# A change to a kernel

A Trainium2 kernel in raw Bass. Each change is traced through the code before it is run; then its result is given, and at the end why.

## The inputs

From the reference program:

~~~python
D_MODEL = 2048
BATCH = 1
SEQ = 256
DEPTH = 1
N_MEM = 256
NORM_EPS = 1e-6
SSD_WIDTH = D_MODEL // 2
SSD_HEAD_DIM = 64
SSD_HEADS = SSD_WIDTH // SSD_HEAD_DIM
SSD_GROUPS = 2
SSD_HEADS_PER_GROUP = SSD_HEADS // SSD_GROUPS
SSD_STATE = 128
SSD_CONV = 4
SSD_CHUNK = 128
SSD_CONV_DIM = SSD_WIDTH + 2 * SSD_GROUPS * SSD_STATE
SSD_IN = SSD_WIDTH + SSD_CONV_DIM + SSD_HEADS
RWKV_WIDTH = D_MODEL - SSD_WIDTH
RWKV_HEAD_DIM = 64
RWKV_HEADS = RWKV_WIDTH // RWKV_HEAD_DIM
RWKV_DECAY_RANK = 96
RWKV_AAA_RANK = 96
RWKV_GATE_RANK = 256
RWKV_IN = 3 * RWKV_WIDTH + RWKV_DECAY_RANK + RWKV_AAA_RANK + RWKV_GATE_RANK
RWKV_LN_EPS = 64e-5
MIX_WIDTH = SSD_WIDTH + RWKV_WIDTH
D_IN = SSD_IN + RWKV_IN
XATTN_HEADS = 4
XATTN_HEAD_DIM = D_MODEL // XATTN_HEADS
D_FF = 4 * D_MODEL
N_Q_HEADS = 16
N_KV_HEADS = 2
HEAD_DIM = 64
Q_PER_KV = N_Q_HEADS // N_KV_HEADS
WINDOW = 128
BLOCK = 128
ATTN_WIDTH = N_Q_HEADS * HEAD_DIM
KV_WIDTH = N_KV_HEADS * HEAD_DIM
SSM_GROUP = 16
def setup_inputs(seed=0):
    out = dict(first_inputs(seed))
    for name, value in second_inputs(seed + 1).items():
        if name != "x":
            out[name + "_2"] = value
    return out
def setup_inputs(seed=0):
    import zlib
    import numpy as np
    out = dict(_drawn_inputs(seed))
    spreads = {}
    factors = {'ssd_conv_b': 5.883,
     'ssd_norm_g': 4.377,
     'rwkv_w2': 6.392,
     'rwkv_a0': 3.647,
     'rwkv_k_k': 4.021,
     'rwkv_k_a': 2.707,
     'rwkv_ln_w': 7.649,
     'rwkv_ln_b': 8.0,
     'norm_x_g': 8.0,
     'norm_mem_g': 8.0,
     'norm_ffn_g': 2.973,
     'attn_norm_g_2': 6.805,
     'b_in_2': 4.392,
     'attn_sinks_2': 17.051,
     'ssm_a_re_2': 64.0,
     'ssm_a_im_2': 30.192,
     'ssm_log_dt_2': 37.48,
     'ssm_b_re_2': 41.376,
     'ssm_b_im_2': 46.216,
     'ssm_c_re_2': 42.456,
     'ssm_c_im_2': 42.584,
     'b_glu_2': 8.0,
     'ffn_norm_g_2': 3.642,
     'conv_b_2': 5.382,
     'final_norm_g_2': 7.755}
    for name, (base, spread) in spreads.items():
        noise = np.random.default_rng([zlib.crc32(name.encode()), seed]).standard_normal(out[name].shape)
        drawn = base * np.exp(spread * noise) if base else spread * noise
        out[name] = __import__('jax').numpy.asarray(drawn.astype(out[name].dtype))
    for name, factor in factors.items():
        out[name] = (out[name] * factor).astype(out[name].dtype)
    return out
~~~

## The kernel

This version passes the check below. Parts that the changes do not touch are left out, as marked.

~~~python
from contextlib import ExitStack
from dataclasses import dataclass
import numpy as np
import concourse.bass as bass
from concourse import mybir
F32 = mybir.dt.float32
F32R = mybir.dt.float32r
I32 = mybir.dt.int32
ACT = mybir.ActivationFunctionType
ALU = mybir.AluOpType
AX = mybir.AxisListType
P = 128
T = 256
D = 2048
KT = D // P
# ... lines 16 to 22 left out
CK = 4
RING = 4
RW = 1024 // P
R0, K0, V0, PG0, PW0, PA0 = 0, RW, 2 * RW, 3 * RW, 3 * RW + 2, 3 * RW + 3
# ... lines 27 to 33 left out
DT_ROW = RANK
NH = 16
Q = 128
NCH = T // Q
# ... lines 38 to 40 left out
XH, XD = 4, 512
# ... lines 42 to 53 left out
for _i, _n in enumerate(["ident", "upper", "upper_in", "lower", "ones", "half_ones", "blocks", "sel"]
                        + [f"lev{k}" for k in range(LEVEL, LEVELS - 1)] + ["dist", "dist_b"]
                        + ["back"] + [f"back{k}" for k in range(1, RW)]):
    CONST_COLS[_n] = _i * P
def constants():
    i, j = np.arange(P)[:, None], np.arange(P)[None, :]
    lev = [((i >> (k + 1)) == (j >> (k + 1))) & (((j >> k) & 1) == 1) & (((i >> k) & 1) == 0)
           for k in range(LEVEL, LEVELS - 1)]
    dist = (i + P - np.arange(2 * P)[None, :]).astype(np.float32)
# ... lines 63 to 69 stand in the diff
    def __init__(self):
        self.at, self.n = {}, 0
# ... lines 72 to 140 left out
class Stream:
    def __init__(self, nc, stack, dram):
        self.nc, self.dram = nc, dram
        def sb(name, shape, dt=F32):
            return stack.enter_context(nc.sbuf_tensor(name, shape, dt))
        def sem(name):
            return stack.enter_context(nc.semaphore(name))
# ... lines 148 to 155 left out
        self.sq = sb("sq", [P, 2, T])
        self.eps = sb("eps", [P, 8])
# ... lines 158 to 161 left out
        self.acc = stack.enter_context(nc.psum_tensor("acc", [P, 4, 512], F32))
        self.work = stack.enter_context(nc.psum_tensor("work", [P, 4, 512], F32))
# ... lines 164 to 184 left out
    def const(self, name, n=P):
        return self.consts[:, CONST_COLS[name]:CONST_COLS[name] + n]
    def par(self, name, i=None, n=1):
        at, cols = PARAMS.at[name]
        if i is None:
            return self.prm[:, at:at + cols]
        return self.prm[:, at + i:at + i + n] if isinstance(i, int) else self.prm[:, bass.ds(i + at, n)]
# ... lines 192 to 195 left out
    def ring(self, stack, tag, parts=True, raw=None):
        nc = self.nc
        def sb(name, shape, dt=F32):
            return stack.enter_context(nc.sbuf_tensor(name + tag, shape, dt))
        place = sb("raw", [P, RING, CK * UNIT])
        self.raw = place if raw is None else raw
        room = sb("ring_room", [P, (PART_AT - ACT_AT) // 4])
        self.hi = sb("hi", [P, RING, CK * UNIT], F32R)
# ... lines 204 to 240 left out
    def sp(self, eng, ph, skip=0):
# ... lines 242 to 248 left out
        slot = (ph.base["c"] + n) % RING
# ... lines 250 to 256 left out
    def act(self, eng, phs, aside=None, emit=None, at=None, last=None, finish=True, beside=None, along=None):
# ... lines 258 to 289 left out
    def act_split(self, eng, ph, v, j, emit=None, squares=None):
# ... lines 291 to 300 left out
        slot = (c0 + n) % RING
# ... lines 302 to 355 left out
    def dve(self, eng, phs, aside=None, at=None, emit=None, last=None, finish=True, beside=None, along=None):
# ... lines 357 to 387 left out
        slot = (ph.base["c"] + n) % RING
# ... lines 389 to 399 left out
        def link(ins):
            steps[0] += 1
            ins.then_inc(self.s_link, 1)
            eng.wait_ge(self.s_link, v * k.links + (b["links"] + steps[0]))
# ... lines 404 to 505 left out
    def pool_finish(self, eng, ph, v, s):
# ... lines 507 to 509 left out
        eng.wait_ge(self.s_fin, v + (b["fin"] + 1))
# ... lines 511 to 524 left out
        eng.tensor_tensor(out[:, :, 1, :], self.th[:, s], out[:, :, 0, :].bitcast(F32),
                          ALU.subtract).then_inc(self.s_pool, 1)
    def pe(self, eng, phs, beside=None, along=None):
# ... lines 528 to 537 left out
    def unit(self, eng, ph, v, j, beside=None):
# ... lines 539 to 543 left out
        for k in range(ph.nc):
# ... lines 545 to 547 left out
            slot = (b["c"] + n) % RING
# ... lines 549 to 556 left out
            for t in range(2):
                out = self.acc[:, s, t * T:(t + 1) * T]
                for q in range(CK):
                    kt = CK * k + q
# ... lines 561 to 602 left out
    def sem(name):
        taken.append(nc.alloc_semaphore(name=name))
        return taken[-1]
    return sem
class Link:
    def __init__(self, eng, s):
        self.eng, self.s, self.n = eng, s, 0
    def __call__(self, ins):
        self.n += 1
        ins.then_inc(self.s, 1)
        self.eng.wait_ge(self.s, self.n)
def over(ap, n):
# ... lines 615 to 620 stand in the diff
        (self.tw, self.dec, self.icl, self.sg, self.ig, self.cs, self.ex, self.kraw, self.scanned, self.ksq, self.nsum,
         self.nroot, self.ninv, self.nback, self.kkn, self.bon, self.bsum, self.ls, self.ps) = (sem(n) for n in (
# ... lines 623 to 625 left out
        self.decays = b["f2"][:].rearrange("p a q -> p (a q)")[:, 0:2048]
        self.vts = low[:].rearrange("p a n -> p (a n)")
        self.slot = lambda i: s.work[:, i // 2, (i % 2) * T:(i % 2 + 1) * T]
        self.link = None
    def step(self, ph, v):
        return v if ph is self.conv else self.conv.units + v if ph is self.z else -1
    def pe(self, eng, ph, v):
        n, s, u, low = self.step(ph, v), self.s, self.u, self.low
        if n == 2:
            eng.wait_ge(s.s_root, self.rw.norm)
            eng.wait_ge(self.lw, 32)
            eng.wait_ge(self.tw, 1)
            for j in range(RW):
                eng.matmul(self.slot(j), low[:, 0, j * P:(j + 1) * P], self.b["tanh"][:], start=True,
                           stop=True).then_inc(self.dec, 1)
        elif n == 3:
            for j in range(RW):
                eng.wait_ge(self.sg, j // 2 + 1)
                eng.matmul(self.slot(j), low[:, 1, j * P:(j + 1) * P], u[:, PA0, :], start=True,
                           stop=True).then_inc(self.icl, 1)
# ... lines 646 to 659 stand in the diff
            eng.wait_ge(self.bon, 1)
            eng.wait_ge(self.kkn, 1)
            for q in range(4):
                eng.matmul(s.work[:, q, :], s.const("half_ones"), self.vts[:, 512 * q:512 * q + 512], start=True,
                           stop=True).then_inc(self.bsum, 1)
    def act(self, eng, ph, v):
        n, s, u, b = self.step(ph, v), self.s, self.u, self.b
        f1, f2 = b["f1"], b["f2"]
        if n == 1:
            eng.wait_ge(s.s_evac, self.rw.base["evac"] + self.rw.units)
            eng.activation(b["tanh"][:], u[:, PW0, :], ACT.Tanh).then_inc(self.tw, 1)
# ... lines 671 to 676 left out
        elif n == 3:
            for j in range(RW):
                eng.wait_ge(self.icl, 2 * (j // 2) + 2)
                ins = eng.activation(b["bb"][:, j, :], self.slot(j), ACT.Sigmoid, bias=s.par("a0", j))
            ins.then_inc(self.ig, 1)
            eng.activation(u[:, PG0:PG0 + 2, :], u[:, PG0:PG0 + 2, :], ACT.Sigmoid)
        elif n == 4:
            eng.wait_ge(self.kraw, 1)
            eng.wait_ge(self.scanned, 1)
# ... lines 686 to 692 stand in the diff
            eng.wait_ge(self.ps, 1)
            eng.activation(f1[:], f1[:], ACT.Exp, scale=-E_HALF)
            eng.activation(b["sfac"][:], b["karg"][:], ACT.Exp, scale=-E_HALF).then_inc(self.ex, 1)
    def dve(self, eng, ph, v):
        n, s, u, b = self.step(ph, v), self.s, self.u, self.b
        f1, f2, kk, bb, mid, karg, nrm = (b[t] for t in ("f1", "f2", "kk", "bb", "mid", "karg", "nrm"))
        k = u[:, K0:K0 + RW, :].rearrange("p a t -> p (a t)")
        kkf, bbf = (t[:].rearrange("p a t -> p (a t)") for t in (kk, bb))
# ... lines 701 to 715 left out
        elif n == 5:
            eng.wait_ge(self.scanned, 1)
            f4 = f1[:].rearrange("p (j c) q -> p j c q", c=2)
# ... lines 719 to 723 left out
        elif n == 6:
            eng.wait_ge(self.nroot, 1)
            self.link(eng.tensor_scalar(nrm[:], nrm[:], 1e-12, None, ALU.max))
            eng.reciprocal(nrm[:], nrm[:]).then_inc(self.ninv, 1)
# ... lines 728 to 732 left out
        elif n == 7:
            self.link(eng.scalar_tensor_tensor(out=k, in0=self.vts, scalar=1.0, in1=k, op0=ALU.add, op1=ALU.mult))
            for j in range(RW):
                ins = eng.scalar_tensor_tensor(out=self.vts[:, j * T:(j + 1) * T], in0=u[:, R0 + j, :],
                                               scalar=s.par("r_k", j), in1=u[:, K0 + j, :],
                                               op0=ALU.mult, op1=ALU.mult)
            ins.then_inc(self.bon, 1)
# ... lines 740 to 746 stand in the diff
            eng.wait_ge(self.ex, 1)
            eng.wait_ge(self.bon, 1)
            eng.tensor_tensor(chunks(bbf), chunks(bbf), f2[:, :, 1:Q + 1], ALU.mult)
            eng.tensor_tensor(chunks(k), chunks(k), f2[:, :, 1:Q + 1], ALU.mult)
def rwkv_prepare(nc, dram, s, u, b, low, lw):
    with ExitStack() as st:
        sem = semaphores(nc, st)
        dpk, tpk = (alloc(nc, st, n, [P, 32 * 32]) for n in ("dpk", "tpk"))
        xs = alloc(nc, st, "xs", [P, 32, 16])
        tmp = alloc(nc, st, "tmp16", [P, 2, 16, 16])
        f1, kk, bb, kr, vt, bt, kt, xpk, zpk = (b[n] for n in ("f1", "kk", "bb", "kr", "vt", "bt", "kt", "xpk", "zpk"))
# ... lines 758 to 766 stand in the diff
            bank = (s.work, s.acc)[c][:, 2 * hh:2 * hh + 2, :].rearrange("p b n -> p (b n)")
            bank = bank.rearrange("p (g t n) -> p g t n", t=2, n=P)
            packed = dpk[:].rearrange("p (q g h t) -> p h g t q", g=8, h=2, t=2)[:, hh, 4 * c:4 * c + 4]
            for at in range(0, P, 32):
# ... lines 771 to 776 stand in the diff
                eng.wait_ge(xsr, 1)
# ... lines 778 to 796 stand in the diff
                                             bb[rows(hh), j, c * Q:(c + 1) * Q], kr[rows(hh), j, c, 0, :],
                                             start=True, stop=True)
                    ins.then_inc(scd, 1)
                eng.wait_ge(evd, 2)
                eng.wait_ge(eva, 2)
                for i, src in enumerate((bb, u[:, K0:K0 + RW, :])):
                    for j in range(RW):
# ... lines 804 to 833 stand in the diff
                    ins = eng.transpose(tpk[:, 496 * h:496 * h + 512], dpk[:, 512 * h:512 * h + 512])
                    link(ins)
                low_part = tpk[:].rearrange("p (k i j) -> p k i j", k=2, j=32)
                x4 = xs[:].rearrange("p (k i) c -> p k i c", k=2)
                eng.wait_ge(xsr, 2)
# ... lines 839 to 852 left out
def rwkv_chunks(nc, dram, s, u, b, low, lw):
    FIRST = 4
    NL = LEVELS - FIRST
    with ExitStack() as st:
        sem = semaphores(nc, st)
# ... lines 858 to 863 left out
        flat = b["f1"][:].rearrange("p a q -> p (a q)")
        sp = flat[:, 0:RW * P].rearrange("p (j h n) -> p j h n", h=2, n=64)
        xms = xm0, xm1
        bb, kr, vt, bt, kt, sfac, xpk, zpk = (b[n] for n in ("bb", "kr", "vt", "bt", "kt", "sfac", "xpk", "zpk"))
# ... lines 868 to 881 left out
        def block_diagonal(eng, out, packed, it):
# ... lines 883 to 885 left out
                                        mine[rows(p)].unsqueeze(2).to_broadcast([64, 4, 4, 16]),
                                        own("blocks", p).rearrange("p h (b c) -> p h b c", c=16), ALU.mult)
# ... lines 888 to 896 stand in the diff
                    for gi in range(2):
                        it = 2 * m + gi
                        at_least(eng, ur, it - 1)
                        block_diagonal(eng, zm[:, gi, :, top], zpk, it).then_inc(zi, 1)
                    for q in range(FIRST, LEVELS - 1):
                        for gi in range(2):
                            it = 2 * m + gi
                            n = NL * 2 * m + 2 * (q - FIRST) + gi
                            if q == FIRST:
                                eng.wait_ge(ma, it + 1)
                            at_least(eng, pr, n - 1)
                            for p in range(2):
                                ins = eng.tensor_tensor(lt[rows(p), gi], ab[rows(p), gi, :, 0, rows(p)],
                                                        own(f"lev{q}", p), ALU.mult)
                            ins.then_inc(ltr, 1)
            @block.vector
            def _(eng):
# ... lines 914 to 919 left out
                for m in range(4):
# ... lines 921 to 930 left out
                    for q in range(FIRST, LEVELS):
                        for gi in range(2):
# ... lines 933 to 940 left out
                            if q < LEVELS - 1:
                                eng.wait_ge(qx, (NL - 1) * 2 * m + 2 * (q - FIRST) + gi + 1)
                                eng.tensor_tensor(quad(xm[:, gi]), quad(xm[:, gi]), paired(bk, 2 - side(q), 0),
                                                  ALU.subtract).then_inc(xr, 1)
# ... lines 945 to 967 left out
            def _(eng):
                for m in range(4):
                    for q in range(FIRST, LEVELS):
                        for gi in range(2):
# ... lines 972 to 974 left out
                            if q < LEVELS - 1:
                                eng.activation(quad(pm[:, gi]), paired(banks[gi], side(q), 0), ACT.Copy).then_inc(pc, 1)
                            else:
                                eng.activation(pm[end, gi], banks[gi][end, 1, 0:256].rearrange("p (h q) -> p h q", h=4),
                                               ACT.Copy).then_inc(pc, 1)
                            if q == LEVELS - 1:
                                eng.wait_ge(rr, it + 1)
                                at_least(eng, ur, it - 1)
                                eng.activation(rh[:, gi], banks[gi][:, 0, 0:256], ACT.Copy,
                                               scale=-1.0).then_inc(rc, 1)
                    for gi in range(2):
# ... lines 986 to 988 left out
                        eng.activation(us[:, gi].rearrange("p (h a n) -> p a h n", a=2, h=2), paired(banks[gi], 0, 256),
                                       ACT.Copy).then_inc(uc, 1)
                    for gi in range(2):
# ... lines 992 to 994 left out
                        eng.activation(u[:, R0 + 2 * g:R0 + 2 * g + 2, c * Q:(c + 1) * Q],
                                       banks[gi][:, 1, 0:256].rearrange("p (a q) -> p a q", a=2),
                                       ACT.Copy).then_inc(yc, 1)
            @block.tensor
            def _(eng):
# ... lines 1000 to 1068 left out
                for m in range(4):
# ... lines 1070 to 1097 left out
                    for gi in range(2):
# ... lines 1099 to 1109 left out
                        if c == 0:
                            for j, hh, h in heads(it):
                                hd = 2 * j + hh
                                out = banks[gi][64 * hh:64 * hh + 64, 2, 64 * (h % 2):64 * (h % 2) + 64]
                                cols = slice(64 * hd, 64 * hd + 64)
# ... lines 1115 to 1138 stand in the diff
            def _(eng):
# ... lines 1140 to 1211 stand in the diff
    return raw
def rwkv(nc, dram, s, u, low, lw, b, scratch):
    wr = s.phase("w_out_r", "w_out_r", 8, 2, 2, s.a0[:, 8:16], "acc")
    with scratch, ExitStack() as early:
        b.update({n: alloc(nc, early, n, shape) for n, shape in (
            ("kr", [P, RW, NCH, 2, Q]), ("vt", [P, NCH, 1024]), ("bt", [P, 1024]), ("kt", [P, 1024]),
# ... lines 1218 to 1224 stand in the diff
    def __init__(self, nc, st, s, u, sem, wr):
        dtt, da, ax, ex, rz, z2, pl = (alloc(nc, st, n, [P, NCH, NH]) for n in (
# ... lines 1227 to 1229 left out
        self.s, self.wr = s, wr
        xdt = u[:, 2 * RW:3 * RW, :].rearrange("p a t -> p (a t)").rearrange("p (c n) -> p c n", c=NCH)
# ... lines 1232 to 1237 left out
        inv = alloc(nc, st, "inv", [P, 2, T])
# ... lines 1239 to 1241 left out
        (dtr, lk, axr, exr, ear, dar, decs, decr, xtr, xdr, bcr, bck, str_, stc, dmr, sgr, ecr, elr, mmr, cxr,
         yr, yd, sqr, smr, inr, outr, hir, pk) = (sem(n) for n in (
# ... lines 1244 to 1248 left out
        self.low = sem("ssd_low")
        flat = lambda t: t.rearrange("p a t -> p (a t)")
# ... lines 1251 to 1268 left out
        def segment(eng, it):
# ... lines 1270 to 1282 left out
            eng.matmul(segments[gi], s.const("lower"), rhs, start=True, stop=True).then_inc(sgr, 1)
        def tensor(eng, n):
# ... lines 1285 to 1297 left out
            elif n == 2:
                eng.wait_ge(dar, 1)
                eng.matmul(s.work[:, 3, 0:NH], s.const("lower"), da[:, 0, :], start=True, stop=True).then_inc(decs, 1)
# ... lines 1301 to 1321 left out
        def scalar(eng):
            eng.activation(ea[:], s.par("a_log"), ACT.Exp).then_inc(ear, 1)
# ... lines 1324 to 1326 left out
            eng.activation(ex[:], ax[:], ACT.Exp, scale=-1.0).then_inc(exr, 1)
            eng.wait_ge(bcr, 1)
            eng.activation(flat(btok[:]), s.work[:, 2, 0:2 * P], ACT.Copy).then_inc(bck, 1)
# ... lines 1330 to 1351 left out
            for g in range(2):
                eng.wait_ge(smr, g + 1)
                eng.activation(inv[:, g, :], sums[g], ACT.Sqrt, scale=1.0 / 512,
                               bias=s.eps[:, 0:1]).then_inc(inr, 1)
# ... lines 1356 to 1365 left out
        def vector(eng):
# ... lines 1367 to 1372 left out
            raw = s.work[:, 0, 0:2 * P].rearrange("p (c n) -> p c n", c=NCH)[:, :, DT_ROW:DT_ROW + NH]
# ... lines 1374 to 1460 left out
        self.dram, self.s, self.scan = dram, s, scan
        self.flat = vx[:].rearrange("p a n -> p (a n)")
        self.mem = self.flat.rearrange("p (a t) -> p a t", t=T)
        self.sq, self.root, self.rstd = kx, kx[:, 1, :], kx[:, 2, :]
# ... lines 1465 to 1518 left out
    scale = XD ** -0.5
    mx, sm = stats[:, 0:8], stats[:, 8:16]
    (scd, mxd, exd, nrd, trd, cpd, pvd, hid, lod, lk) = (sem(n) for n in (
        "scores", "maxima", "exps", "probs_normed", "probs_turned", "probs_copied", "outputs",
        "outputs_high", "outputs_low", "vector_link_x"))
    bank = lambda i: (s.work if i < 4 else s.acc)[:, i % 4, :]
    raw = qx[:].rearrange("p (r a) t -> p r (a t)", r=RING)
    with nc.Block() as block:
        @block.sync
        def _(eng):
            eng.wait_ge(scd, 8)
            s.prefetch(eng, fo, raw)
# ... lines 1531 to 1559 left out
        def _(eng):
            for i in range(8):
                eng.wait_ge(mxd, i + 1)
                eng.activation(pe_[:, i, :], bank(i)[:, 0:T], ACT.Exp, bias=mx[:, i:i + 1], scale=scale,
                               accum_out=sm[:, i:i + 1]).then_inc(exd, 1)
            for h in range(XH):
                eng.wait_ge(trd, h + 1)
                eng.activation(pt[:, h].rearrange("p m q -> p (m q)"), bank(h), ACT.Copy).then_inc(cpd, 1)
            for n in range(8):
                eng.wait_ge(pvd, n + 1)
                eng.activation(a1[:, 2 * n:2 * n + 2, 0, :], bank(4 + n % 4).rearrange("p (a t) -> p a t", a=2),
                               ACT.Copy).then_inc(hid, 1)
        @block.vector
        def _(eng):
            link = Link(eng, lk)
            for i in range(8):
                eng.wait_ge(scd, i + 1)
                link(eng.tensor_reduce(mx[:, i:i + 1], bank(i)[:, 0:T], AX.X, ALU.max))
                eng.tensor_scalar(mx[:, i:i + 1], mx[:, i:i + 1], -scale, None, ALU.mult).then_inc(mxd, 1)
            for i in range(8):
                eng.wait_ge(exd, i + 1)
                link(eng.reciprocal(sm[:, i:i + 1], sm[:, i:i + 1]))
                eng.tensor_scalar(pe_[:, i, :], pe_[:, i, :], sm[:, i:i + 1], None, ALU.mult).then_inc(nrd, 1)
            for n in range(8):
                eng.wait_ge(hid, n + 1)
                eng.tensor_tensor(a1[:, 2 * n:2 * n + 2, 1, :], bank(4 + n % 4).rearrange("p (a t) -> p a t", a=2),
                                  a1[:, 2 * n:2 * n + 2, 0, :].bitcast(F32), ALU.subtract).then_inc(lod, 1)
# ... lines 1587 to 1589 left out
        def _(eng):
            for ph in phs:
                s.sp(eng, ph)
        @block.scalar
        def _(eng):
            s.act(eng, phs)
        @block.vector
        def _(eng):
            s.dve(eng, phs)
        @block.gpsimd
        def _(eng):
            s.pool(eng, phs)
        @block.tensor
        def _(eng):
            s.pe(eng, phs)
def attentions(nc, dram, s, u, wr, raw):
    with ExitStack() as st:
        sem = semaphores(nc, st)
# ... lines 1608 to 1627 left out
                    def _(eng):
                        s.sp(eng, wr, skip=RING)
                        for c in range(8):
                            s.load(eng, ws, c, c)
                            if c >= 4:
                                memory.sp(eng, c - 4)
                        s.sp(eng, ws, skip=8)
                        for ph in phs[1:]:
                            s.sp(eng, ph)
                    @block.scalar
                    def _(eng):
                        scan.scalar(eng)
                        s.act(eng, phs, beside=(q, memory.act))
                    @block.vector
                    def _(eng):
                        scan.vector(eng)
                        s.dve(eng, phs, last=wr, beside=(q, memory.dve))
                    @block.gpsimd
                    def _(eng):
                        scan.pool(eng)
                        s.pool(eng, [ws])
                        memory.pool(eng)
                    @block.tensor
                    def _(eng):
                        for n in range(wr.units):
                            s.unit(eng, wr, n, n, beside=scan.tensor)
                        s.pe(eng, phs, beside=(q, memory.pe))
# ... lines 1655 to 1681 left out
        for kt in range(KT):
# ... lines 1683 to 1717 left out
        eng.scalar_tensor_tensor(out=s.x[:, kt, :], in0=s.x[:, kt, :], scalar=s.par(g, kt), in1=self.first,
                                 op0=ALU.mult, op1=ALU.mult)
class StateTables:
    def __init__(self, nc, dram, s, stack, states, sem):
        self.dram, self.s, self.states = dram, s, states
# ... lines 1723 to 1758 left out
        link = self.link = Link(eng, self.links)
# ... lines 1760 to 1780 left out
        link, em, sqs, s = self.link, self.em, self.sqs, self.s
# ... lines 1782 to 1813 left out
        link, em, w1, w2 = self.link, self.em, self.w1, self.w2
# ... lines 1815 to 2059 left out
        cols = slice(hs[0], hs[-1] + 1)
        sinks = self.s.par("sinks")[:, cols]
        mxs, link = self.mxs[:, n, cols], self.link
# ... lines 2063 to 2069 left out
        cols = slice(hs[0], hs[-1] + 1)
        sm, link = self.sm[:, n, cols], self.link
# ... lines 2072 to 2089 left out
        self.dram, self.s, self.ua, self.pa, self.gates, self.branch, self.window = (
            dram, s, ua, pa, gates, branch, window)
# ... lines 2092 to 2184 left out
        eng.scalar_tensor_tensor(out=self.ua[:, S2 + q, :], in0=self.ua[:, S2 + q, :], scalar=self.s.par("d2", q),
                                 in1=self.ybank(q), op0=ALU.mult, op1=ALU.add).then_inc(self.mixed, 1)
    def dve(self, eng, previous):
        s, gates = self.s, self.gates
        link = Link(eng, self.lk)
# ... lines 2190 to 2205 left out
        for _ in range(self.LEAD):
# ... lines 2207 to 2242 left out
def feed_forwards(nc, dram, s, a1, fo, raw, out_dram, states):
    with ExitStack() as st:
        sem = semaphores(nc, st)
# ... lines 2246 to 2279 left out
        w0, raw = 4 * GA2 // 2, 6
# ... lines 2281 to 2290 left out
        g2 = s.phase("glu_v", "glu", 2, 1, 4, s.a0, "glu_val", out=s.a0, t0=4, src=gl, w0=2)
        bb = s.phase("br_attn", "br_attn", 2, 2, 2, ah, "br_attn", out=ub, t0=12, w0=12)
# ... lines 2293 to 2295 left out
        for q, t0 in enumerate((0, KT, 2 * KT)):
            n = min(KT, FT2 - t0)
            gate = s.phase("gate", "up_gate", n // 2, 4, 2, s.a0, "gate", out=ub, g="c2", g0=3 * t0, p0=t0,
# ... lines 2299 to 2312 left out
        with nc.Block() as block:
            @block.sync
            def _(eng):
# ... lines 2316 to 2336 left out
            def _(eng):
                s.act(eng, ffn + [pa], aside=tables.act_waves, at=ffn[1], finish=False, beside=(fo, steps))
                for c in range(pw.units * pw.nc):
                    s.act_chunk(eng, pw, c // 4, c // 4, c % 4)
                    window.act(eng, c)
                for v in range(ps.units):
                    s.act_split(eng, ps, v, v)
                    if 2 * v < raw:
                        eng.wait_ge(s.s_free, pw.base["u"] + 2 * v + 2)
                        for i in range(4 * v, 4 * v + 4):
                            eng.activation(ub[:, i, :], ub[:, i, :], ACT.Sigmoid, bias=s.par("b_in", GA2 + i))
                    if v:
                        s.act_finish(eng, ps, v - 1, (ps.base["u"] + v - 1) % 2)
                s.act(eng, [ba], last=ps, finish=False)
                s.act(eng, phs, aside=space.act_last, at=bc, last=ba, beside=(down, closing.act_table))
                closing.act(eng)
            @block.vector
            def _(eng):
# ... lines 2355 to 2371 left out
            def _(eng):
                eng.tensor_tensor(s.gg[:], s.par("final1_g"), s.par("norm2_g"), ALU.mult)
                tables.pool_angles(eng)
                s.pool(eng, ffn[0:2])
                tables.pool_factors(eng)
                tables.pool_tables(eng, 0)
                s.pool(eng, ffn[2:6])
                tables.pool_tables(eng, 1)
                s.pool(eng, ffn[6:])
                tables.stores_done(eng)
                window.pool(eng)
                s.pool(eng, phs)
            @block.tensor
            def _(eng):
                s.pe(eng, ffn + [pa])
                for v in range(pw.units):
                    s.unit(eng, pw, v, v, beside=window.pe)
                for v in range(ps.units):
                    s.unit(eng, ps, v, v, beside=space.pe)
                for v in range(ba.units):
                    s.unit(eng, ba, v, v, beside=lambda eng, c: space.pe(eng, ps.units * ps.nc + c))
                space.outputs(eng, 3)
                s.pe(eng, phs)
                closing.pe(eng)
def build(nc, dram, out_dram):
    with ExitStack() as whole:
        s = Stream(nc, whole, dram)
        s_load = [whole.enter_context(nc.semaphore(f"inputs_loaded{i}")) for i in range(4)]
        s_const = whole.enter_context(nc.semaphore("constants_loaded"))
        s_prm = whole.enter_context(nc.semaphore("parameters_loaded"))
        s_zero = whole.enter_context(nc.semaphore("pads_zeroed"))
        u, wr, raw = mixers(nc, dram, s, s_load, s_prm, s_const, s_zero)
        states = nc.dram_tensor("state_tables", (4, P, S5_COLS), F32, kind="Internal").ap()
        a1, fo, raw = attentions(nc, dram, s, u, wr, raw)
        feed_forwards(nc, dram, s, a1, fo, raw, out_dram, states)
def alloc(nc, stack, name, shape, dt=F32):
    return stack.enter_context(nc.sbuf_tensor(name, shape, dt))
# ... lines 2409 to 2412 left out
def mixers(nc, dram, s, s_load, s_prm, s_const, s_zero):
    with ExitStack() as st:
        u = alloc(nc, st, "u", [P, U_TILES, T])
        low = alloc(nc, st, "low", [P, 2, 1024])
        sem = semaphores(nc, st)
        lw = sem("low_rank_loaded")
        b = {n: alloc(nc, st, n, shape) for n, shape in (
# ... lines 2420 to 2426 stand in the diff
            s.ring(rg, "_in")
            def loaded(eng, pv):
                if pv % 2 == 0:
                    eng.wait_ge(s_load[pv // 2], 16)
            emit = s.phase("emit", "", KT // 2, 0, 2, None, "emit", out=s.a0, g="norm_mix_g", src=loaded,
                           squares=u[:, 2 * KT:3 * KT, :])
# ... lines 2433 to 2438 left out
            mix = MixStart(s, u, low, lw, b, rw, conv, z, sem)
            with nc.Block() as block:
                @block.sync
                def _(eng):
                    n = KT * T // 4
                    flat = s.x[:].rearrange("p a b -> p (a b)")
                    eng.dma_start(s.prm[:], dram["prm"]).then_inc(s_prm, 16)
                    for c in range(RING):
                        eng.dma_start(flat[:, c * n:(c + 1) * n], dram["x"][:, c * n:(c + 1) * n]).then_inc(s_load[c], 16)
                        s.load(eng, rw, c, c)
                    eng.dma_start(s.consts[:], dram["consts"]).then_inc(s_const, 16)
                    s.sp(eng, rw, skip=RING)
                    eng.dma_start(low[:, 0, :], dram["w2"]).then_inc(lw, 16)
                    eng.dma_start(low[:, 1, :], dram["a2"]).then_inc(lw, 16)
                    s.sp(eng, conv)
                    s.sp(eng, z)
                @block.scalar
                def _(eng):
                    eng.wait_ge(s_zero, 1)
                    eng.activation(s.eps[:, 2:3], s.eps[:, 0:1], ACT.Copy)
                    eng.wait_ge(s_prm, 16)
                    s.act(eng, phs, emit=emit, along=mix.act)
                @block.vector
                def _(eng):
                    zero_pads(eng, s, s_zero)
                    eng.wait_ge(s_zero, 1)
                    eng.wait_ge(s_prm, 16)
                    s.dve(eng, phs, emit=emit, along=mix.dve)
                @block.tensor
                def _(eng):
                    s.pe(eng, phs, along=mix.pe)
        wr, raw = rwkv(nc, dram, s, u, low, lw, b, scratch)
    return u, wr, raw
def tiled(a):
    rows, cols = a.shape
# ... lines 2474 to 2486 left out
    def cols(a, b):
        return w[:, a:b]
# ... lines 2489 to 2555 left out
def kernel(**inputs):
# ... lines 2557 to 2560 left out
    dram = {n: nc.dram_tensor("in_" + n, a.shape, F32, kind="ExternalInput").ap() for n, a in arrays.items()}
# ... lines 2562 to 2566 left out
~~~

## The check

Each version is built for the chip and then run in the instruction-level simulator with its race detector on. The run must end, and the outputs must be finite and agree with the reference within bounds. A version can fail by a data race, a semaphore race, a deadlock, NaN or inf, wrong values, a read of memory that it has not written, or a refusal by the build. The simulator fills memory that was never written with NaN and refuses most reads of bytes that still belong to an earlier tile.

## Change 1, to the kernel above

~~~diff
--- before.py
+++ after.py
@@ -63,7 +63,7 @@
     dist = np.where((dist >= 0) & (dist < P), dist, 1e32)
     parts = [i == j, i < j, i <= j, i > j, i >= 0 * j, (i // 64) == (j // 64), (i // 16) == (j // 16),
              (j % 16) == 2 * (j // 16) + i // 64] + lev
-    back = [i == 2 * k + j // 64 for k in range(RW)]
+    back = [i % 32 == 2 * k + j // 64 for k in range(RW)]
     square = lambda m: np.asarray(m, np.float32) * np.ones((P, P), np.float32)
     return np.concatenate([square(m) for m in parts] + [dist.astype(np.float32)] + [square(m) for m in back], axis=1)
 class Params:
@@ -615,6 +615,14 @@
     return ap.unsqueeze(1).to_broadcast([ap.shape[0], n, ap.shape[1]])
 def spread(ap, n):
     return ap.unsqueeze(2).to_broadcast([ap.shape[0], ap.shape[1], n])
+def head_rows(j):
+    return slice(32 * (j % 4), 32 * (j % 4) + 32)
+def head_slot(psum, j):
+    return psum[:, j % 4, (j // 4) * T:(j // 4 + 1) * T]
+def head_sums(s, j):
+    return s.const("sel")[:, 16 * (j // 4):16 * (j // 4) + 32]
+def head_back(s, j):
+    return s.const("back", RW * P)[head_rows(j), (j // 4) * P:(j // 4 + 1) * P]
 class MixStart:
     def __init__(self, s, u, low, lw, b, rw, conv, z, sem):
         self.s, self.u, self.low, self.lw, self.b, self.rw, self.conv, self.z = s, u, low, lw, b, rw, conv, z
@@ -646,14 +654,14 @@
         elif n == 5:
             eng.wait_ge(self.ksq, 1)
             for j in range(RW):
-                ins = eng.matmul(s.acc[0:16, 2, 0:T], s.const("sel")[:, 16 * j:16 * j + 16],
-                                 self.decays[:, j * T:(j + 1) * T], start=j == 0, stop=j == RW - 1)
+                ins = eng.matmul(s.acc[head_rows(j), 2, 0:T], head_sums(s, j), self.decays[:, j * T:(j + 1) * T],
+                                 start=j < 4, stop=j >= 4)
             ins.then_inc(self.nsum, 1)
         elif n == 7:
             eng.wait_ge(self.ninv, 1)
             eng.wait_ge(self.ig, 1)
             for j in range(RW):
-                ins = eng.matmul(self.slot(j), s.const("back", RW * P)[0:16, j * P:(j + 1) * P], self.b["nrm"][:],
+                ins = eng.matmul(head_slot(s.work, j), head_back(s, j), self.b["nrm"][head_rows(j), :],
                                  start=True, stop=True)
             ins.then_inc(self.nback, 1)
         elif n == 9:
@@ -686,7 +694,7 @@
             eng.activation(self.decays, b["kk"][:].rearrange("p a t -> p (a t)"), ACT.Square).then_inc(self.ksq, 1)
         elif n == 5:
             eng.wait_ge(self.nsum, 1)
-            eng.activation(b["nrm"][:], s.acc[0:16, 2, 0:T], ACT.Sqrt).then_inc(self.nroot, 1)
+            eng.activation(b["nrm"][:], s.acc[:, 2, 0:T], ACT.Sqrt).then_inc(self.nroot, 1)
         elif n == 7:
             eng.wait_ge(self.cs, 1)
             eng.activation(f2[:], f1[:], ACT.Exp, scale=E_HALF).then_inc(self.ps, 1)
@@ -740,7 +748,10 @@
         elif n == 8:
             eng.wait_ge(self.nback, 1)
             eng.wait_ge(self.ksq, 1)
-            eng.tensor_tensor(kkf, kkf, s.work[:].rearrange("p a b -> p (a b)"), ALU.mult).then_inc(self.kkn, 1)
+            for h in range(2):
+                ins = eng.tensor_tensor(kk[:, 4 * h:4 * h + 4, :], kk[:, 4 * h:4 * h + 4, :],
+                                        s.work[:, :, h * T:(h + 1) * T], ALU.mult)
+            ins.then_inc(self.kkn, 1)
             eng.wait_ge(self.kkn, 1)
             self.link(eng.tensor_tensor(bbf, kkf, bbf, ALU.mult))
         elif n == 9:
@@ -758,9 +769,13 @@
         vts = vt[:].rearrange("p c a -> p (c a)")
         v = u[:, V0:V0 + RW, :].rearrange("p a t -> p (a t)")
         f4 = f1[:].rearrange("p (j c) q -> p j c q", c=2)
-        ls, vtr, vcp, bvr, xsr = (sem(n) for n in ("vector_link_p", "v_turned", "v_copied", "bonus_ready", "x_cleared"))
-        hat, scd, evd, eva, tts = (sem(n) for n in (
-            "b_and_k_ready", "blocks_scored", "blocks_by_vector", "blocks_by_scalar", "hats_turned"))
+        ls, vtr, bsc, bvr, xsr = (sem(n) for n in (
+            "vector_link_p", "v_turned", "bonus_copied", "bonus_ready", "x_cleared"))
+        hat, scd, evd, eva, tts, tcp, gsr = (sem(n) for n in (
+            "hats_ready", "blocks_scored", "blocks_by_vector", "blocks_by_scalar", "hats_turned", "hats_copied",
+            "gates_summed"))
+        flat_low = low[:].rearrange("p a n -> p (a n)")
+        kkf = kk[:].rearrange("p a t -> p (a t)")
         rows = lambda hh: slice(64 * hh, 64 * hh + 64)
         order = (1, 0)
         def blocks(eng, c, hh, store):
@@ -771,6 +786,10 @@
                 ins = store(packed[at:at + 32], bank[at:at + 32, :, :, at:at + 32])
             return ins
         with nc.Block() as block:
+            @block.sync
+            def _(eng):
+                eng.wait_ge(bvr, 1)
+                eng.dma_start(low[:], dram["g2"]).then_inc(lw, 16)
             @block.gpsimd
             def _(eng):
                 eng.memset(xs[:], 0.0).then_inc(xsr, 1)
@@ -778,19 +797,15 @@
                 for i in range(16):
                     ins = eng.memset(xs[:, i:32:16, i:i + 1], 1.0)
                 ins.then_inc(xsr, 1)
+                eng.wait_ge(hat, 2)
+                eng.wait_ge(bsc, 1)
+                eng.tensor_tensor(kkf, flat_low, v, ALU.mult).then_inc(bvr, 1)
             @block.tensor
             def _(eng):
-                for c in range(NCH):
-                    for j in range(RW):
-                        ins = eng.transpose(s.acc[:, 2 * c + j // 4, (j % 4) * P:(j % 4 + 1) * P],
-                                            u[:, V0 + j, c * Q:(c + 1) * Q], s.const("ident"))
-                ins.then_inc(vtr, 1)
-                eng.wait_ge(hat, 1)
-                for c in order:
-                    if c == 1:
-                        eng.wait_ge(vcp, 1)
-                    else:
-                        eng.wait_ge(bvr, 1)
+                for i, c in enumerate(order):
+                    eng.wait_ge(hat, i + 1)
+                    if c == 0:
+                        eng.wait_ge(bsc, 1)
                     for j in range(RW):
                         for hh in range(2):
                             ins = eng.matmul((s.work, s.acc)[c][:, 2 * hh + j // 4, (j % 4) * P:(j % 4 + 1) * P],
@@ -804,30 +819,43 @@
                         ins = eng.transpose(s.work[:, 2 * i + j // 4, (j % 4) * P:(j % 4 + 1) * P],
                                             src[:, j, 0:Q], s.const("ident"))
                 ins.then_inc(tts, 1)
+                for c in range(NCH):
+                    for j in range(RW):
+                        ins = eng.transpose(s.acc[:, 2 * c + j // 4, (j % 4) * P:(j % 4 + 1) * P],
+                                            u[:, V0 + j, c * Q:(c + 1) * Q], s.const("ident"))
+                ins.then_inc(vtr, 1)
+                eng.wait_ge(lw, 48)
+                eng.wait_ge(tcp, 1)
+                for j in range(RW):
+                    for q in range(2):
+                        ins = eng.matmul(s.work[:, j // 2, (j % 2) * T:(j % 2 + 1) * T], low[:, q, j * P:(j + 1) * P],
+                                         u[:, PG0 + q, :], start=q == 0, stop=q == 1)
+                ins.then_inc(gsr, 1)
             @block.scalar
             def _(eng):
-                eng.wait_ge(vtr, 1)
-                eng.activation(vts, s.acc[:].rearrange("p a b -> p (a b)"), ACT.Copy).then_inc(vcp, 1)
+                eng.activation(flat_low, s.work[:].rearrange("p a b -> p (a b)"), ACT.Copy).then_inc(bsc, 1)
                 for i, c in enumerate(order):
                     eng.wait_ge(scd, i + 1)
                     blocks(eng, c, 1, lambda o, i: eng.activation(o, i, ACT.Copy, scale=-1.0)).then_inc(eva, 1)
                 eng.wait_ge(tts, 1)
                 eng.activation(bt[:], s.work[:, 0:2, :].rearrange("p a b -> p (a b)"), ACT.Copy)
-                eng.activation(kt[:], s.work[:, 2:4, :].rearrange("p a b -> p (a b)"), ACT.Copy)
+                eng.activation(kt[:], s.work[:, 2:4, :].rearrange("p a b -> p (a b)"), ACT.Copy).then_inc(tcp, 1)
+                eng.wait_ge(vtr, 1)
+                eng.activation(vts, s.acc[:].rearrange("p a b -> p (a b)"), ACT.Copy)
+                eng.wait_ge(gsr, 1)
+                eng.activation(flat_low, s.work[:].rearrange("p a b -> p (a b)"), ACT.Copy)
             @block.vector
             def _(eng):
                 link = Link(eng, ls)
+                for c in order:
+                    eng.tensor_tensor(kr[:, :, c, 0, :], kk[:, :, c * Q:(c + 1) * Q], f4[:, :, c, 0:Q],
+                                      ALU.mult).then_inc(hat, 1)
                 for c in range(NCH):
-                    ins = eng.tensor_tensor(kr[:, :, c, 0, :], kk[:, :, c * Q:(c + 1) * Q], f4[:, :, c, 0:Q], ALU.mult)
-                ins.then_inc(hat, 1)
-                eng.wait_ge(vtr, 1)
-                eng.tensor_tensor(v, v, s.work[:].rearrange("p a b -> p (a b)"), ALU.mult).then_inc(bvr, 1)
+                    eng.tensor_tensor(kr[:, :, c, 1, :], u[:, R0:R0 + RW, c * Q:(c + 1) * Q], f4[:, :, c, 1:Q + 1],
+                                      ALU.mult)
                 for i, c in enumerate(order):
                     eng.wait_ge(scd, i + 1)
                     blocks(eng, c, 0, lambda o, i: eng.tensor_scalar(o, i, -1.0, None, ALU.mult)).then_inc(evd, 1)
-                for c in range(NCH):
-                    eng.tensor_tensor(kr[:, :, c, 1, :], u[:, R0:R0 + RW, c * Q:(c + 1) * Q], f4[:, :, c, 1:Q + 1],
-                                      ALU.mult)
                 eng.wait_ge(evd, 2)
                 eng.wait_ge(eva, 2)
                 for h in range(2):
@@ -888,9 +916,6 @@
             return ins
         top, end = slice(0, Q // 2), slice(Q // 2, Q)
         with nc.Block() as block:
-            @block.sync
-            def _(eng):
-                eng.dma_start(low[:], dram["g2"]).then_inc(lw, 16)
             @block.gpsimd
             def _(eng):
                 for m in range(4):
@@ -1115,24 +1140,23 @@
                                 eng.matmul(out, bt[:, cols], us[:, gi, column(h):column(h) + 64], start=True, stop=False)
                                 ins = eng.matmul(out, kt[:, cols], vt[:, 0, cols], start=False, stop=True)
                             ins.then_inc(sr, 1)
-def rwkv_output(nc, s, u, b, low, lw, wr):
+def rwkv_output(nc, s, u, b, low, wr):
     with ExitStack() as st:
         sem = semaphores(nc, st)
-        g2 = low
         room = alloc(nc, st, "next_room", [P, (NEXT_RING - U_TILES * T - 2 * 1024 - 16 * (Q + 1) - 2 * RW * T)])
         raw = alloc(nc, st, "next_raw", [P, RING, CK * UNIT])
         yv = alloc(nc, st, "yv", [P, RW, T])
-        inv = alloc(nc, st, "yinv", [16, T])
-        kk = b["kk"]
+        inv = alloc(nc, st, "yinv", [P, T])
         flat = lambda t: t.rearrange("p a t -> p (a t)")
-        y, bonus = u[:, R0:R0 + RW, :], u[:, V0:V0 + RW, :]
+        y, bonus, squares = u[:, R0:R0 + RW, :], b["kk"], u[:, K0:K0 + RW, :]
+        gates = low[:].rearrange("p a n -> p (a n)").rearrange("p (j t) -> p j t", t=T)
         bones = s.const("half_ones")
-        ms, md, sq, vs, ro, iv, vb, gs, bb, fin, hi, lk = (sem(n) for n in (
+        ms, md, sq, vs, ro, iv, vb, gy, bb, fin, hi, lk, pk = (sem(n) for n in (
             "mean_sums", "centred", "centred_squared", "variance_sums",
-            "deviation_ready", "deviation_inverse", "deviation_back", "gate_product", "bonus_biased", "mixed",
-            "mixed_high", "vector_link_o"))
-        slot = lambda psum, i: psum[:, i // 2, (i % 2) * T:(i % 2 + 1) * T]
+            "deviation_ready", "deviation_inverse", "deviation_back", "centred_gated", "bonus_gated", "mixed",
+            "mixed_high", "vector_link_o", "pool_link_o"))
         cols = lambda q: slice(512 * q, 512 * q + 512)
+        two = lambda q: slice(2 * q, 2 * q + 2)
         mixed = lambda q, part: s.a0[:, RW + 2 * q:RW + 2 * q + 2, part, :]
         with nc.Block() as block:
             @block.sync
@@ -1140,72 +1164,66 @@
                 s.prefetch(eng, wr, raw)
             @block.tensor
             def _(eng):
-                def gates(j0):
-                    for j in range(j0, j0 + 4):
-                        for q in range(2):
-                            ins = eng.matmul(slot(s.work, j), g2[:, q, j * P:(j + 1) * P], u[:, PG0 + q, :],
-                                             start=q == 0, stop=q == 1)
-                        if j % 2 == 1:
-                            ins.then_inc(gs, 1)
                 for q in range(4):
                     eng.matmul(s.acc[:, q, :], bones, flat(y)[:, cols(q)], start=True, stop=True).then_inc(ms, 1)
                 for j in range(RW):
                     eng.wait_ge(sq, j // 2 + 1)
-                    if j == 0:
-                        eng.wait_ge(md, 1)
-                    ins = eng.matmul(s.acc[0:16, 0, 0:T], s.const("sel")[:, 16 * j:16 * j + 16], kk[:, j, :],
-                                     start=j == 0, stop=j == RW - 1)
+                    ins = eng.matmul(s.work[head_rows(j), 0, 0:T], head_sums(s, j), squares[:, j, :],
+                                     start=j < 4, stop=j >= 4)
                 ins.then_inc(vs, 1)
-                eng.wait_ge(lw, 48)
-                gates(0)
+                eng.wait_ge(md, 4)
                 eng.wait_ge(iv, 1)
-                for i in range(RW):
-                    ins = eng.matmul(slot(s.acc, i), s.const("back", RW * P)[0:16, i * P:(i + 1) * P], inv[:],
-                                     start=True, stop=True)
-                    if i % 2 == 1:
-                        ins.then_inc(vb, 1)
-                gates(4)
+                for j in range(RW):
+                    ins = eng.matmul(head_slot(s.acc, j), head_back(s, j), inv[head_rows(j), :], start=True, stop=True)
+                ins.then_inc(vb, 1)
             @block.gpsimd
             def _(eng):
-                for j in range(RW):
-                    ins = eng.tensor_scalar(u[:, V0 + j, :], u[:, V0 + j, :], s.par("ln_b", j), None, ALU.add)
-                ins.then_inc(bb, 1)
+                link = Link(eng, pk)
+                for q in range(4):
+                    for j in (2 * q, 2 * q + 1):
+                        ins = eng.tensor_scalar(bonus[:, j, :], bonus[:, j, :], s.par("ln_b", j), None, ALU.add)
+                    link(ins)
+                    eng.tensor_tensor(bonus[:, two(q), :], bonus[:, two(q), :], gates[:, two(q), :],
+                                      ALU.mult).then_inc(bb, 1)
             @block.scalar
             def _(eng):
                 eng.activation(s.eps[:, 4:5], s.eps[:, 1:2], ACT.Sqrt)
                 for q in range(4):
                     eng.wait_ge(md, q + 1)
-                    eng.activation(flat(kk[:])[:, cols(q)], flat(yv[:])[:, cols(q)], ACT.Square).then_inc(sq, 1)
+                    eng.activation(squares[:, two(q), :], yv[:, two(q), :], ACT.Square).then_inc(sq, 1)
                 eng.wait_ge(vs, 1)
-                eng.activation(inv[:], s.acc[0:16, 0, 0:T], ACT.Sqrt, scale=1.0 / 64,
-                               bias=s.eps[0:16, 1:2]).then_inc(ro, 1)
+                eng.activation(inv[:], s.work[:, 0, 0:T], ACT.Sqrt, scale=1.0 / 64, bias=s.eps[:, 1:2]).then_inc(ro, 1)
                 for q in range(4):
                     eng.wait_ge(fin, q + 1)
-                    eng.activation(mixed(q, 0), yv[:, 2 * q:2 * q + 2, :], ACT.Copy).then_inc(hi, 1)
+                    eng.activation(mixed(q, 0), yv[:, two(q), :], ACT.Copy).then_inc(hi, 1)
             @block.vector
             def _(eng):
                 link = Link(eng, lk)
+                def gate(q):
+                    eng.wait_ge(sq, q + 1)
+                    for j in (2 * q, 2 * q + 1):
+                        ins = eng.scalar_tensor_tensor(out=yv[:, j, :], in0=yv[:, j, :], scalar=s.par("ln_w", j),
+                                                       in1=gates[:, j, :], op0=ALU.mult, op1=ALU.mult)
+                    ins.then_inc(gy, 1)
                 def low_part(q):
                     eng.wait_ge(hi, q + 1)
-                    eng.tensor_tensor(mixed(q, 1), yv[:, 2 * q:2 * q + 2, :], mixed(q, 0).bitcast(F32), ALU.subtract)
+                    eng.tensor_tensor(mixed(q, 1), yv[:, two(q), :], mixed(q, 0).bitcast(F32), ALU.subtract)
                 for q in range(4):
                     eng.wait_ge(ms, q + 1)
                     eng.scalar_tensor_tensor(out=flat(yv[:])[:, cols(q)], in0=s.acc[:, q, :], scalar=-1.0 / 64,
                                              in1=flat(y)[:, cols(q)], op0=ALU.mult, op1=ALU.add).then_inc(md, 1)
+                gate(0)
                 eng.wait_ge(ro, 1)
                 eng.reciprocal(inv[:], inv[:]).then_inc(iv, 1)
-                eng.wait_ge(sq, 4)
-                eng.wait_ge(bb, 1)
+                for q in range(1, 4):
+                    gate(q)
                 for q in range(4):
-                    eng.wait_ge(vb, q + 1)
-                    link(eng.tensor_tensor(flat(yv[:])[:, cols(q)], flat(yv[:])[:, cols(q)], s.acc[:, q, :], ALU.mult))
-                    for j in (2 * q, 2 * q + 1):
-                        ins = eng.scalar_tensor_tensor(out=yv[:, j, :], in0=yv[:, j, :], scalar=s.par("ln_w", j),
-                                                       in1=u[:, V0 + j, :], op0=ALU.mult, op1=ALU.add)
-                    link(ins)
-                    eng.wait_ge(gs, q + 1)
-                    eng.tensor_tensor(flat(yv[:])[:, cols(q)], flat(yv[:])[:, cols(q)], s.work[:, q, :],
-                                      ALU.mult).then_inc(fin, 1)
+                    eng.wait_ge(gy, q + 1)
+                    eng.wait_ge(vb, 1)
+                    link(eng.tensor_tensor(yv[:, two(q), :], yv[:, two(q), :],
+                                           s.acc[:, 2 * (q % 2):2 * (q % 2) + 2, (q // 2) * T:(q // 2 + 1) * T], ALU.mult))
+                    eng.wait_ge(bb, q + 1)
+                    eng.tensor_tensor(yv[:, two(q), :], yv[:, two(q), :], bonus[:, two(q), :], ALU.add).then_inc(fin, 1)
                     if q:
                         low_part(q - 1)
                 low_part(3)
@@ -1218,7 +1236,7 @@
             ("xpk", [P, 16 * 32]), ("zpk", [P, 16 * 32]))})
         rwkv_prepare(nc, dram, s, u, b, low, lw)
         rwkv_chunks(nc, dram, s, u, b, low, lw)
-    raw = rwkv_output(nc, s, u, b, low, lw, wr)
+    raw = rwkv_output(nc, s, u, b, low, wr)
     return wr, raw
 class ChunkedScan:
     LEAD = 4
@@ -2420,7 +2438,7 @@
             ("f1", [P, 2 * RW, Q + 1]), ("kk", [P, RW, T]), ("bb", [P, RW, T]))}
         scratch = ExitStack()
         b.update({n: alloc(nc, scratch, n, shape) for n, shape in (
-            ("f2", [P, 2 * RW, Q + 1]), ("tanh", [P, T]), ("nrm", [16, T]), ("mid", [P, 2 * RW]), ("karg", [P, RW]),
+            ("f2", [P, 2 * RW, Q + 1]), ("tanh", [P, T]), ("nrm", [P, T]), ("mid", [P, 2 * RW]), ("karg", [P, RW]),
             ("sfac", [P, RW]))})
         alloc(nc, scratch, "mix_room", [P, 8832 - 2 * 16 * (Q + 1) - 2 * RW * T - 2 * T - 4 * RW])
         with ExitStack() as rg:
~~~

### Trace

1. Hunks in order.
- `constants`: `back` row test becomes `i % 32`; same columns.
- Helpers: `head_rows`, `head_slot`, `head_sums`, `head_back`.
- `MixStart.pe`: n=5 sums go to four 32-row groups of acc bank 2; n=7 products use K=32 and go to work bank `j % 4`.
- `MixStart.act`: the Sqrt takes 128 rows.
- `MixStart.dve` n=8: kk is multiplied in two halves.
- `rwkv_prepare`: semaphores `bsc`, `tcp`, `gsr` added, `vcp` gone; the g2 DMA moves in; Pool forms the bonus in kk; V transposes move late; gate matmuls and a copy into low are added; kr work is reordered.
- `rwkv_chunks`: the g2 DMA is removed.
- `rwkv_output`: gates come from low, bonus from kk, squares go to u K0; semaphores `gy`, `pk` added; Pool and Vector work is rewritten.
- Call site loses `lw`; `nrm` becomes [P,T].

2. Does the 32-column slice of `sel` put each head where `back` expects it? `sel` column 16m+c is one when c = 2m + i//64. For j=0, columns 0:32 give c=0,1 (m=0), and c'=18,19 (m=1). For j=4, columns 16:48 give c'=2,3 and 20,21. Quadrant j%4 thus holds tile j in rows 0,1 and tile j+4 in rows 2,3, with copies in rows 18 to 21 and zeros elsewhere. `head_back` for j=0 has ones where i%32 = col//64 (rows 0,1); for j=4, k=1, rows 2,3. For j=7 both agree on rows 98,99. Copies and zero rows meet zero weights.

3. Do the zero rows create inf? Sqrt(0)=0, then `tensor_scalar(nrm[:], nrm[:], 1e-12, None, ALU.max)` and a reciprocal give 1e12, finite; times 0 it is 0. In the output block, `bias=s.eps[:, 1:2]` keeps the root above zero; that column is already read on all rows by `eng.activation(s.eps[:, 4:5], s.eps[:, 1:2], ACT.Sqrt)`.

4. Does `start=j < 4` let one group clear another? j=0..3 write quadrants 0..3 of one bank; j=4..7 return with start false. The Trainium skill's PSUM page says a starting matmul clears the bank only on the quadrants written, so j=1 leaves quadrant 0's bits set and j=4 adds. All 128 rows are written before `s.acc[:, 2, 0:T]` is read. Column tiles may share a bank on disjoint partitions.

5. Row tiles of one tiling mode must not write one bank and quadrant at once. In `head_slot`, j=0 and 4 use bank 0 from rows 0:32; j=3 and 7 use bank 3 from rows 96:128. Each bank has a single row tile. Operand partitions agree: `head_back` and `nrm[head_rows(j), :]` both start at 32(j%4), a legal tile start. Shapes are [32,128] and [32,256] into [128,256].

6. n=8: h=1 multiplies kk[4:8] by `s.work[:, :, T:2T]`, which is j=4..7. Only h=1 increments `kkn`. The PSUM page calls VectorE's queue strict FIFO and says attached increments fire at completion; the printed `bon` loop depends on a last-instruction increment in the same way, with its readers using all eight tiles. The following wait on `kkn` therefore covers both halves.

7. `rwkv_prepare`, first read: Scalar copies work into `flat_low` with no wait. Who orders it after the `bsum` matmuls, which read low and write work in the preceding Block? The removed g2 DMA in `rwkv_chunks` also overwrote low in a fresh Block with no wait, after those reads. Blocks order their engines' compute at their ends; the new copy starts in a later Block too.

8. Scoring: Vector runs order (1,0), so `hat`=1 means kr chunk 1 and `hat`=2 chunk 0, matching `eng.wait_ge(hat, i + 1)`. Chunk 1 writes acc, no longer holding V in this Block; chunk 0 writes work and waits `bsc`. Chunk kr row-1 writes touch other bytes than the row-0 slices PE reads.

9. Pool waits `hat` 2 and `bsc` 1, then writes kk from low and v, all SBUF. Both kk readers have finished at `hat` 2. v is only read, so the later V transposes still see the original. Sync waits `bvr`, then loads g2 over low; `lw` goes 32 to 48 with one DMA pending.

10. PE tail: `evd` 2 and `eva` 2 free both PSUM tensors before the hat transposes (work) and V transposes (acc). Gates wait `lw` 48 and `tcp` 1. `tcp` sits on the kt copy, after bt on Scalar, so all work banks are read. In bank 0, j=0 finishes both q before j=1 starts and clears bits, so its data remain. Scalar then waits `vtr`, copies V, waits `gsr`, and overwrites low after PE's g2 reads. The chain Scalar's first copy, `bsc`, Pool, `bvr`, DMA, `lw`, PE, `gsr`, Scalar orders every use of low in this Block.

11. Deadlock? PE at `lw` needs Sync, which needs Pool, which needs Vector's two hats and Scalar's first copy; neither waits on PE. Scalar's path `scd`, `tts`, `tcp`, `vtr`, `gsr` follows PE's order, and PE issues `vtr` before waiting `tcp`. No cycle.

12. kk and low must survive `rwkv_chunks`. Its printed unpacking omits kk and its only printed use of low was the DMA. Lines 858-863 and 868-881 are left out, so another alias cannot be excluded there, though nothing printed shows one.

13. `rwkv_output` PE: variance sums use work bank 0, so Vector may still read acc. The back products wait `md` 4 and `iv` 1, and `vb` sits on the last matmul, which completes last by the TensorE page's program-order rule. Squares overwrite K0, which is last read in the Blocks before this one.

14. Vector: `gate(q)` waits `sq` q+1, after Scalar has read yv pair q. The `gy` wait orders the next multiply. For q=0 it reads banks 0,1 first half (j=0,1); q=2 reads banks 0,1 second half (j=4,5); q=3 banks 2,3 second half (j=6,7). Then `bb` q+1 and the add, with `link` between.

15. Pool: two bias adds, the `pk` link on the second, then the product with gates and `bb`. Each core takes its share in order and the link waits for the second add on all cores. The arithmetic, yv·ln_w·g·inv + (bonus+ln_b)·g, equals the former (yv·inv·ln_w + bonus+ln_b)·g. Gates in flat order j·T match `gates[:, j, :]`.

16. Space: `nrm` and `yinv` keep 256 columns per partition, and the language reserves fewer-row tensors on all partitions, so there is no growth.

17. Forecast: no fault is found. The riskiest new access is low's threefold reuse in prepare, closed by `eng.wait_ge(lw, 48)` and `eng.wait_ge(gsr, 1)`. Residual doubt lies in kk's life through the unseen lines of `rwkv_chunks` and the build's handling of row tiles at 96.

Verdict before the run: it passes the check (chance of passing: 82 in 100).

### Result

The version passed the check. It also gave the right result on a Trainium2 chip.

## Why change 1 passed

A near version failed with a data race:

~~~text
PsumBankConflict: PSUM bank conflict (core 0): DVE READ(acc) and the earlier PE WRITE(acc) both use PSUM bank 0, partitions 0-31, and nothing orders them: the earlier instruction is PE instruction #3181 and engine DVE is only synchronized with PE instructions through #3180.
Prior Instruction I-4152 :  PE Matmult out=[dt.float32@acc_set+256:[[2048, 128], [1, 256]]] in=[dt.float32@yinv_set:[[256, 32], [1, 256]], dt.float32@consts_set+1664:[[2560, 32], [1, 128]]] start_tensor_calc=True stop_tensor_calc=True tile_size=(32, 128) tile_position=(0, 0) 
[cut]
~~~

From that version to this one:

~~~diff
--- before.py
+++ after.py
@@ -1176,6 +1176,5 @@
                 for j in range(RW):
                     ins = eng.matmul(head_slot(s.acc, j), head_back(s, j), inv[head_rows(j), :], start=True, stop=True)
-                    if j % 4 == 3:
-                        ins.then_inc(vb, 1)
+                ins.then_inc(vb, 1)
             @block.gpsimd
             def _(eng):
@@ -1221,5 +1220,5 @@
                 for q in range(4):
                     eng.wait_ge(gy, q + 1)
-                    eng.wait_ge(vb, q // 2 + 1)
+                    eng.wait_ge(vb, 1)
                     link(eng.tensor_tensor(yv[:, two(q), :], yv[:, two(q), :],
                                            s.acc[:, 2 * (q % 2):2 * (q % 2) + 2, (q // 2) * T:(q // 2 + 1) * T], ALU.mult))
~~~

The easiest place to break is the last stretch of `rwkv_output`, where PE refills `s.acc` through `head_slot` and Vector reads it. `head_slot` puts j and j+4 in one bank: j=0 takes columns 0 to 255 of bank 0, and j=4 takes columns 256 to 511. The first trip of Vector reads the first halves of banks 0 and 1 (j=0 and 1).

The near version incremented `vb` at j=3 and at j=7, and Vector waited `q // 2 + 1`, which is 1 for q=0. The data of j=0 to 3 was then complete, but PE's j=4 write to `acc_set+256` was not ordered with the read. The message says exactly this: PE #3181 writes bank 0, and DVE is synchronised only through #3180. The +256 offset and `tile_position=(0, 0)` fit j=4, so #3180 is likely j=3.

The passing version increments once, after the loop (`ins.then_inc(vb, 1)`), and every trip has `eng.wait_ge(vb, 1)`. The TensorE skill page says matmuls complete in program order, so j=7 covers all eight. The deciding rule is in the PSUM skill page and in the message: two engines must be ordered by bank and 32-partition quadrant, disjoint columns included.

The trace in hindsight. Step 13 decided it: `vb` "sits on the last matmul, which completes last", so no back product is in flight when Vector reads `s.acc`. Step 14 listed the right halves and banks but did not say that a wait for the first four alone would collide with j=4, and step 17 ranked the reuse of `low` as riskiest instead. Steps 12 and 17 left open lines of `rwkv_chunks` that are not printed; the simulator pass settles that `kk` and `low` survive there in the checked run, and that the build accepts row tiles starting at 96. The chip run separately gave the right result.

To carry over. When a PSUM layout change puts an early and a late matmul output in the two halves of one bank, check that the reader waits for the last write to that bank and quadrant, or that the late write waits for the reader; a wait only for the columns it reads is not enough.
